# A change to a kernel

A Trainium2 kernel in Tile. Each change is traced through the code before it is run; then its result is given, and at the end why.

## The inputs

From the reference program:

~~~python
D_MODEL = 2048
BATCH = 1
SEQ = 512
DEPTH = 2
CHUNK = 64
Q_BLOCK = 128
ROPE_THETA = 500000.0
NORM_EPS = 1e-6
NEG_INF = -1e30
PLE_DIM = 256
HEAD_DIM = 128
A_HEADS = 6
A_Q_RANK = 384
A_KV_RANK = 256
A_NOPE = 128
A_ROPE = 64
A_V = 128
A_WIDTH = A_HEADS * A_V
B_HEADS = 5
B_WIDTH = B_HEADS * HEAD_DIM
IDX_HEADS = 8
IDX_DIM = 64
TOPK_MAX = 256
C_HEADS = 5
C_QK = 64
C_V = 128
C_WIDTH = C_HEADS * C_V
D_MIX = A_WIDTH + B_WIDTH + C_WIDTH
IN_SPLITS = (A_Q_RANK, A_KV_RANK, A_ROPE, A_WIDTH,
             B_WIDTH, B_WIDTH, B_WIDTH, IDX_HEADS * IDX_DIM, IDX_DIM, IDX_HEADS, B_WIDTH,
             C_HEADS * 2 * C_QK, C_HEADS * 2 * C_QK, C_WIDTH, C_WIDTH)
D_IN = sum(IN_SPLITS)
kernel_name = "hybrid_mla_dsa_diff_streaming_block"
_drawn_inputs = setup_inputs
def setup_inputs(seed: int = 0) -> dict:
    key = jax.random.key(seed)
    ks = jax.random.split(key, 20)
    f32 = jnp.float32
    nrm = lambda k, shape, sc: jax.random.normal(k, shape, f32) * sc
    x = nrm(ks[0], (BATCH, SEQ, D_MODEL), 1.0)
    p = nrm(ks[1], (DEPTH, BATCH, SEQ, PLE_DIM), 1.0)
    start = jax.random.randint(ks[2], (BATCH, 1), 0, 64, dtype=jnp.int32) * CHUNK
    positions = (start + jnp.arange(SEQ, dtype=jnp.int32)[None, :]).astype(jnp.int32)
    return {
        "x": x,
        "p": p,
        "positions": positions,
        "w_in": nrm(ks[3], (DEPTH, D_MODEL, D_IN), D_MODEL ** -0.5),
        "w_uq": nrm(ks[4], (DEPTH, A_Q_RANK, A_HEADS * (A_NOPE + A_ROPE)), A_Q_RANK ** -0.5),
        "w_ukv": nrm(ks[5], (DEPTH, A_KV_RANK, A_HEADS * (A_NOPE + A_V)), A_KV_RANK ** -0.5),
        "w_o": nrm(ks[6], (DEPTH, D_MIX, D_MODEL), D_MIX ** -0.5),
        "norm_g": 1.0 + nrm(ks[7], (DEPTH, D_MODEL), 0.02),
        "q_norm_g": 1.0 + nrm(ks[8], (DEPTH, A_Q_RANK), 0.02),
        "kv_norm_g": 1.0 + nrm(ks[9], (DEPTH, A_KV_RANK), 0.02),
        "lam_q1": nrm(ks[10], (DEPTH, C_QK), 0.1),
        "lam_k1": nrm(ks[11], (DEPTH, C_QK), 0.1),
        "lam_q2": nrm(ks[12], (DEPTH, C_QK), 0.1),
        "lam_k2": nrm(ks[13], (DEPTH, C_QK), 0.1),
        "subln_g": 1.0 + nrm(ks[14], (DEPTH, C_V), 0.02),
        "w_ple": nrm(ks[15], (DEPTH, PLE_DIM, D_MODEL), PLE_DIM ** -0.5),
        "w_pg": nrm(ks[16], (DEPTH, D_MODEL, D_MODEL), D_MODEL ** -0.5),
        "final_g": 1.0 + nrm(ks[17], (D_MODEL,), 0.02),
    }
def setup_inputs(seed=0):
    import zlib
    import numpy as np
    out = dict(_drawn_inputs(seed))
    spreads = {}
    factors = {'norm_g': 3.819,
     'q_norm_g': 8.0,
     'kv_norm_g': 8.0,
     'lam_q1': 3.705,
     'lam_k1': 5.165,
     'subln_g': 8.0,
     'final_g': 7.986,
     'lam_q2': 8.0,
     'lam_k2': 3.418}
    for name, (base, spread) in spreads.items():
        noise = np.random.default_rng([zlib.crc32(name.encode()), seed]).standard_normal(out[name].shape)
        drawn = base * np.exp(spread * noise) if base else spread * noise
        out[name] = __import__('jax').numpy.asarray(drawn.astype(out[name].dtype))
    for name, factor in factors.items():
        out[name] = (out[name] * factor).astype(out[name].dtype)
    return out
~~~

## The kernel

This version passes the check below.

~~~python
import math
from contextlib import ExitStack
import numpy as np
import concourse.bass as bass
import concourse.tile as tile
from concourse import mybir
from concourse.masks import make_identity
from concourse._compat import with_exitstack
F32 = mybir.dt.float32
F32R = mybir.dt.float32r
BF16 = mybir.dt.bfloat16
I32 = mybir.dt.int32
AF = mybir.ActivationFunctionType
ALU = mybir.AluOpType
AX = mybir.AxisListType
PSUM = bass.MemoryType.PSUM
DEPTH, SEQ, D = 2, 512, 2048
KT = D // 128
NB = SEQ // 128
PLE = 256
EPS = 1e-6
NEG = -1e30
TAKEN = -3e38
A_H, B_H, C_H, I_H = 6, 5, 5, 8
SC_A = 192 ** -0.5
SC_B = 128 ** -0.5
SC_C = 64 ** -0.5
LAM_INIT = [0.8 - 0.6 * math.exp(-0.3 * i) for i in range(DEPTH)]
O_CQ, O_CKV, O_KR, O_GA = 0, 384, 640, 704
O_QB = O_GA + 768
O_KB, O_VB = O_QB + 640, O_QB + 1280
O_QI = O_QB + 1920
O_KI = O_QI + 512
O_WI = O_KI + 64
O_GB = O_WI + 8
O_QC = O_GB + 640
O_KC, O_VC, O_GC = O_QC + 640, O_QC + 1280, O_QC + 1920
def rope_order():
    first, freq = [], []
    for r in (0, 2, 1, 3):
        for second in (0, 1):
            for i in range(8):
                freq.append(4 * i + r)
                first.append(1 - second)
    return np.array(freq), np.array(first)
FREQ, FIRST = rope_order()
PERM_A = np.where(FIRST == 1, FREQ, FREQ + 32)
PERM_B = np.concatenate([np.where(FIRST[:32] == 1, FREQ[:32] // 2, FREQ[:32] // 2 + 16), np.arange(32, 128)])
PERM_C = np.concatenate([np.where(FIRST[:16] == 1, FREQ[:16] // 4, FREQ[:16] // 4 + 8), np.arange(16, 64)])
PERM_C2 = np.concatenate([PERM_C, PERM_C + 64])
SWAP = [i ^ 8 for i in range(32)]
def in_tiles():
    t = {}
    for j in range(3):
        t["cq", j] = O_CQ + 128 * j + np.arange(128)
    for j in range(2):
        t["ckv", j] = O_CKV + 128 * j + np.arange(128)
    t["krki", 0] = np.concatenate([O_KR + PERM_A, O_KI + PERM_C])
    for j in range(4):
        t["qi", j] = O_QI + 128 * j + PERM_C2
    for j in range(A_H):
        t["ga", j] = O_GA + 128 * j + np.arange(128)
    for j in range(B_H):
        t["qb", j] = O_QB + 128 * j + PERM_B
        t["kb", j] = O_KB + 128 * j + PERM_B
        t["gb", j] = O_GB + 128 * j + np.arange(128)
    for j in range(C_H):
        t["qc", j] = O_QC + 128 * j + PERM_C2
        t["kc", j] = O_KC + 128 * j + PERM_C2
        t["gc", j] = O_GC + 128 * j + np.arange(128)
    t["vb", 0] = O_VB + np.arange(384)
    t["vb", 1] = np.concatenate([O_VB + 384 + np.arange(256), O_WI + np.arange(8)])
    t["vc", 0] = O_VC + np.arange(384)
    t["vc", 1] = O_VC + 384 + np.arange(256)
    return t
IN_TILES = in_tiles()
IN_GROUPS = [
    [("cq", 0), ("cq", 1), ("cq", 2), ("krki", 0)],
    [("ckv", 0), ("ckv", 1), ("qi", 0), ("qi", 1)],
    [("vb", 1)],
    [("vc", 0)],
    [("vc", 1)],
    [("vb", 0)],
    [("qi", 2), ("qi", 3), ("qc", 0), ("kc", 0)],
    [("qc", 1), ("kc", 1), ("qc", 2), ("kc", 2)],
    [("qc", 3), ("kc", 3), ("qc", 4), ("kc", 4)],
    [("qb", 0), ("kb", 0), ("qb", 1), ("kb", 1)],
    [("qb", 2), ("kb", 2), ("qb", 3), ("kb", 3)],
    [("qb", 4), ("kb", 4), ("ga", 0), ("ga", 1)],
    [("ga", 2), ("ga", 3), ("ga", 4), ("ga", 5)],
    [("gc", 0), ("gc", 1), ("gc", 2), ("gc", 3)],
    [("gc", 4), ("gb", 0), ("gb", 1), ("gb", 2)],
    [("gb", 3), ("gb", 4)],
]
GROUP_COLS = [np.concatenate([IN_TILES[x] for x in g]) for g in IN_GROUPS]
N_SLOTS = 59
N_RAW = 8
N_TMP = 5
SHARE = 0.55
GAP = object()
MIX_ORDER = list(range(0, 6)) + list(range(11, 16)) + list(range(6, 11))
class Stream:
    def __init__(self, shapes):
        self.off, o = [], 0
        for kt, cols in shapes:
            self.off.append((o, kt, cols))
            o += 128 * kt * cols
        self.size = o
S_IN = Stream([(2, len(c)) for c in GROUP_COLS for _ in range(8)])
S_D = Stream([(2, 512) for _ in range(32)])
S_PLE = Stream([(2, 512) for _ in range(4)])
S_UQ = Stream([(kt, 384) for _ in range(3) for kt in (2, 1)])
S_UKV = Stream([(2, n) for _ in range(3) for n in (384, 128)])
CC_NG, CC_QG, CC_KVG, CC_SUB, CC_FIN = 0, 32, 38, 42, 44
N_CC = 60
def host_arrays(inputs):
    a = {k: np.asarray(v) for k, v in inputs.items()}
    def chunks(w, cols):
        k = w.shape[0] // 128
        x = w[:, cols].reshape(k // 2, 2, 128, len(cols))
        return x.transpose(0, 2, 1, 3).reshape(-1)
    w_in = np.stack([np.concatenate([chunks(a["w_in"][i], c) for c in GROUP_COLS]) for i in range(DEPTH)])
    def square(w):
        return np.stack([np.concatenate([chunks(w[i], np.arange(512 * g, 512 * g + 512)) for g in range(4)])
                         for i in range(DEPTH)])
    order = np.concatenate([128 * m + np.arange(128) for m in MIX_ORDER])
    w_o = square(a["w_o"][:, order])
    w_pg = square(a["w_pg"])
    w_ple = square(a["w_ple"])
    uq, ukv = [], []
    for i in range(DEPTH):
        q, kv = [], []
        for j in range(3):
            h = (2 * j, 2 * j + 1)
            cols = np.concatenate([192 * x + np.arange(128) for x in h] + [192 * x + 128 + PERM_A for x in h])
            x = a["w_uq"][i][:, cols].reshape(3, 128, 384)
            q += [x[:2].transpose(1, 0, 2).reshape(-1), x[2].reshape(-1)]
            cols = np.concatenate([256 * h[0] + np.arange(128)] + [256 * x + 128 + np.arange(128) for x in h])
            kv += [chunks(a["w_ukv"][i], cols), chunks(a["w_ukv"][i], 256 * h[1] + np.arange(128))]
        uq.append(np.concatenate(q))
        ukv.append(np.concatenate(kv))
    def col(g):
        return g.reshape(-1, 128).T
    cc = np.concatenate([col(a["norm_g"]), col(a["q_norm_g"]), col(a["kv_norm_g"]), col(a["subln_g"]),
                         col(a["final_g"])], axis=1)
    lam = np.stack([a["lam_q1"], a["lam_k1"], a["lam_q2"], a["lam_k2"]], axis=1).reshape(1, DEPTH * 256)
    base = (500000.0 ** (np.arange(32) / 32.0)).astype(np.float32)
    inv = (np.float32(1.0) / base).astype(np.float32)
    rc = np.zeros((128, 8), np.float32)
    for half in range(2):
        s = slice(64 * half, 64 * half + 64)
        rc[s, 0] = inv[FREQ]
        rc[s, 1] = np.where(FIRST == 1, -1.0, 1.0)
    rc[:32, 2] = 1.0
    for half in range(2):
        rc[64 * half:64 * half + 16, 4] = 1.0
    rc[:, 3] = 1.0 - rc[:, 2]
    rc[:, 5] = 1.0 - rc[:, 4]
    c = np.ascontiguousarray
    return {
        "x": c(a["x"][0].T), "p": c(a["p"][:, 0].transpose(0, 2, 1)), "positions": c(a["positions"]),
        "w_in": w_in, "w_o": w_o, "w_pg": w_pg, "w_ple": w_ple,
        "w_uq": np.stack(uq), "w_ukv": np.stack(ukv), "cc": c(cc), "lam": c(lam), "rc": rc,
    }
@with_exitstack
def trunk(ctx: ExitStack, tc: tile.TileContext, t, out):
    nc = tc.nc
    PE, ACT, DVE, POOL = nc.tensor, nc.scalar, nc.vector, nc.gpsimd
    const = ctx.enter_context(tc.tile_pool(name="const", bufs=1))
    big = ctx.enter_context(tc.tile_pool(name="big", bufs=N_SLOTS))
    dram = ctx.enter_context(tc.tile_pool(name="dram", bufs=1, space=bass.MemoryType.DRAM))
    wts = ctx.enter_context(tc.tile_pool(name="wts", bufs=3))
    work = ctx.enter_context(tc.tile_pool(name="work", bufs=2))
    small = ctx.enter_context(tc.tile_pool(name="small", bufs=8))
    psum = ctx.enter_context(tc.tile_pool(name="psum", bufs=4, space=PSUM))
    def f32(ap):
        return ap.bitcast(F32)
    def slot(dt=F32):
        return big.tile([128, 512], dt, name="g", tag="g")
    def tmp():
        return work.tile([128, 512], F32, name="t", tag="t", bufs=N_TMP)
    def raw_slot(dt=F32):
        return big.tile([128, 512], dt, name="z", tag="z", bufs=N_RAW)
    def fetched():
        return work.tile([128, 512], F32, name="v", tag="v", bufs=2)
    def at():
        return psum.tile([128, 512], F32, name="at", tag="at")
    def pp():
        return psum.tile([128, 512], F32, name="pp", tag="pp")
    def sm(n=1):
        return small.tile([128, 4], F32, name="sm", tag="sm", bufs=16)[:, :n]
    identf = const.tile([128, 128], F32, name="identf")
    make_identity(nc, identf)
    identb = const.tile([128, 128], BF16, name="identb")
    DVE.tensor_copy(identb, identf)
    ones = const.tile([128, 2], F32R, name="ones")
    DVE.tensor_copy(ones, identf[:, 0:1].to_broadcast([128, 2]))
    DVE.tensor_scalar(ones, f32(ones), 0.0, 1.0, op0=ALU.mult, op1=ALU.add)
    maskb = const.tile([128, 64], BF16, name="maskb")
    DVE.memset(maskb, 0.0)
    DVE.memset(maskb[0:64], NEG)
    cc = const.tile([128, N_CC], F32, name="cc")
    nc.sync.dma_start(cc, t["cc"])
    rc = const.tile([128, 8], F32, name="rc")
    nc.sync.dma_start(rc, t["rc"])
    def split_into(hi, lo, src):
        ACT.activation(hi, src, AF.Copy)
        DVE.tensor_tensor(lo, src, f32(hi), op=ALU.subtract)
    TOP, LOW = slice(0, 64), slice(64, 128)
    def stack(y):
        res = []
        for a, b in ((TOP, LOW), (LOW, TOP)):
            o = slot(F32R)
            ACT.activation(o[a], y[a], AF.Copy)
            DVE.tensor_tensor(o[b], y[a], f32(o[a]), op=ALU.subtract)
            res.append(o)
        return res
    def twice(y, half, lo=None):
        a, b = (TOP, LOW) if half == 0 else (LOW, TOP)
        hi = slot(F32R)
        ACT.activation(hi[a], y[a], AF.Copy)
        ACT.activation(hi[b], y[a], AF.Copy)
        both = lo is None
        if both:
            lo = slot(F32R)
        DVE.tensor_tensor(lo[a], y[a], f32(hi[a]), op=ALU.subtract)
        if both:
            DVE.tensor_tensor(lo[b], y[a], f32(hi[a]), op=ALU.subtract)
        return hi, lo
    def split(src):
        hi, lo = slot(F32R), slot(F32R)
        split_into(hi, lo, src)
        return hi, lo
    acc = const.tile([128, 512], F32, name="acc")
    def add_square(src, first):
        if first:
            ACT.activation(acc, src, AF.Square)
        else:
            s = tmp()
            ACT.activation(s, src, AF.Square)
            POOL.tensor_tensor(acc, acc, s, op=ALU.add)
    def col_sums(parts):
        ps = at()
        for b in range(NB):
            for n, s in enumerate(parts):
                PE.matmul(ps[:, 2 * b:2 * b + 2], s[:, 128 * b:128 * b + 128], ones, start=(n == 0), stop=(n == 1))
        return ps[:, 0:2 * NB:2]
    def rsqrt(dst, src, n, size):
        DVE.tensor_scalar(dst[:, :n], src, 1.0 / size, EPS, op0=ALU.mult, op1=ALU.add)
        ACT.activation(dst[:, :n], dst[:, :n], AF.Sqrt)
        DVE.reciprocal(dst[:, :n], dst[:, :n])
    def spread(cols):
        ps = at()
        for b in range(NB):
            PE.transpose(ps[:, 128 * b:128 * b + 128], cols[:, b:b + 1].to_broadcast([128, 128]), identf)
        return ps
    def chunk(name, layer, stream, idx, gcols=None):
        off, kt, cols = stream.off[idx]
        raw = wts.tile([128, 1024], F32, name="wr", tag="wr")[:, :kt * cols]
        src = t[name]
        nc.sync.dma_start(raw, bass.AP(tensor=src.tensor, offset=src.offset + layer * stream.size + off,
                                       ap=[[kt * cols, 128], [1, kt * cols]]))
        res = []
        for k in range(kt):
            r = raw[:, k * cols:(k + 1) * cols]
            hi = wts.tile([128, 512], F32R, name="wh", tag="wh", bufs=4)[:, :cols]
            lo = wts.tile([128, 512], F32R, name="wl", tag="wl", bufs=4)[:, :cols]
            if gcols is None:
                ACT.activation(hi, r, AF.Copy)
                DVE.tensor_tensor(lo, r, f32(hi), op=ALU.subtract)
            else:
                g = gcols[k]
                ACT.activation(hi, r, AF.Copy, scale=g)
                DVE.scalar_tensor_tensor(lo, r, g, f32(hi), op0=ALU.mult, op1=ALU.subtract)
            res.append((hi, lo))
        return res
    def mm3(ps, l, r, start, stop):
        PE.matmul(ps, l[0], r[0], start=start, stop=False)
        PE.matmul(ps, l[0], r[1], start=False, stop=False)
        PE.matmul(ps, l[1], r[0], start=False, stop=stop)
    def mm2(ps, q, qs, hi, lo, n, half, start, stop):
        a = TOP if half == 0 else LOW
        PE.matmul(ps, q[:, qs], hi[:, :n], start=start, stop=False)
        PE.matmul(ps, q[a, qs], lo[a, :n], start=False, stop=stop)
    def mm_us(n):
        return max(0.107, n * 0.000422)
    def cut(x, s):
        return (x[0][:, s], x[1][:, s])
    streams, done = [], set()
    class Side:
        def __init__(self, gen, share):
            self.gen, self.share, self.budget, self.need, self.alive = gen, share, 0.0, None, True
            streams.append(self)
        def step(self):
            if not self.alive or (self.need is not None and self.need not in done):
                return False
            self.need = None
            got = next(self.gen, None)
            if got is None:
                self.alive = False
                return False
            if got is GAP:
                return False
            if isinstance(got, tuple):
                self.need = got
                return True
            self.budget -= got
            return True
    def pump(us):
        for s in streams:
            s.budget = min(s.budget + s.share * us, 4.0)
            while s.budget > 0 and s.step():
                pass
    def finish(key):
        while key not in done:
            for s in list(streams):
                s.step()
    def products(ps, src, us, load, one):
        nm = len(ps)
        for c in range(8):
            w = load(c)
            if c < 7:
                for k in range(2):
                    for m in range(nm):
                        one(m, w[k], src(2 * c + k), c == 0 and k == 0, False)
                    pump(3 * nm * us)
            else:
                for m in range(nm):
                    for k in range(2):
                        one(m, w[k], src(2 * c + k), False, k == 1)
                    if m % 2:
                        pump(12 * us)
            yield c
        yield ps
    def group_t(name, layer, stream, first, nm, src, gcol=None):
        ps = [pp() for _ in range(nm)]
        def load(c):
            g = None if gcol is None else [cc[:, gcol + 2 * c + k:gcol + 2 * c + k + 1] for k in range(2)]
            return chunk(name, layer, stream, first + c, g)
        def one(m, w, x, start, stop):
            mm3(ps[m], cut(w, slice(128 * m, 128 * m + 128)), x, start, stop)
        yield from products(ps, src, 0.216, load, one)
    def group_tok(name, layer, stream, first, n, src, gcol):
        ps = [pp() for _ in range(NB)]
        def load(c):
            return chunk(name, layer, stream, first + c, [cc[:, gcol + 2 * c + k:gcol + 2 * c + k + 1] for k in range(2)])
        def one(b, w, x, start, stop):
            mm3(ps[b][:, :n], cut(x, slice(128 * b, 128 * b + 128)), w, start, stop)
        yield from products(ps, src, mm_us(n), load, one)
    hs = {}
    def input_tile(k):
        while len(hs) < min(k + 4, KT):
            j = len(hs)
            tag = ("e", "th", "tl")[j // 2 % 3]
            raw = work.tile([128, 1280], F32, name="x", tag=tag, bufs=1)
            nc.sync.dma_start(raw[:, :1024].rearrange("p (k n) -> p k n", k=2),
                              t["x"][128 * j:128 * j + 256, :].rearrange("(k p) n -> p k n", k=2))
            for i in range(2):
                hs[j + i] = split(raw[:, 512 * i:512 * i + 512])
            for i in range(2):
                add_square(raw[:, 512 * i:512 * i + 512], j + i == 0)
        return hs[k]
    lam_c = const.tile([128, DEPTH], F32, name="lam_c")
    sub_c = const.tile([128, DEPTH], F32, name="sub_c")
    def lambdas():
        lamv = slot()
        nc.sync.dma_start(lamv, bass.AP(tensor=t["lam"].tensor, offset=t["lam"].offset, ap=[[0, 128], [1, 512]]))
        for i in range(DEPTH):
            d = sm(4)
            junk = slot()
            for j in range(2):
                o = 256 * i + 128 * j
                DVE.scalar_tensor_tensor(junk[:, :64], lamv[:, o:o + 64], 1.0, lamv[:, o + 64:o + 128],
                                         op0=ALU.mult, op1=ALU.mult, accum_out=d[:, j:j + 1])
            ACT.activation(d[:, 2:4], d[:, 0:2], AF.Exp)
            DVE.tensor_tensor(lam_c[:, i:i + 1], d[:, 2:3], d[:, 3:4], op=ALU.subtract)
            DVE.tensor_scalar(lam_c[:, i:i + 1], lam_c[:, i:i + 1], LAM_INIT[i], None, op0=ALU.add)
            DVE.tensor_scalar(sub_c[:, i:i + 1], cc[:, CC_SUB + i:CC_SUB + i + 1], 1.0 - LAM_INIT[i], None,
                              op0=ALU.mult)
    cosA = const.tile([128, 512], F32, name="cosA")
    sinA = const.tile([128, 512], F32, name="sinA")
    def angles():
        posi = work.tile([128, 512], I32, name="posi", tag="e", bufs=1)
        nc.sync.dma_start(posi, bass.AP(tensor=t["positions"].tensor, offset=t["positions"].offset,
                                        ap=[[0, 128], [1, 512]]))
        ang = slot()
        DVE.tensor_copy(ang, posi)
        DVE.tensor_scalar(ang, ang, rc[:, 0:1], None, op0=ALU.mult)
        magic = 1.5 * 2.0 ** 23
        for r, quarter in ((sinA, 0.0), (cosA, 0.25)):
            n = slot()
            DVE.tensor_scalar(n, ang, 1.0 / (2 * math.pi), quarter, op0=ALU.mult, op1=ALU.add)
            DVE.tensor_scalar(n, n, magic, magic, op0=ALU.add, op1=ALU.subtract)
            DVE.scalar_tensor_tensor(r, n, -6.28125, ang, op0=ALU.mult, op1=ALU.add)
            DVE.scalar_tensor_tensor(r, n, -1.93500518798828125e-3, r, op0=ALU.mult, op1=ALU.add)
            DVE.scalar_tensor_tensor(r, n, -3.0199159819567529e-7, r, op0=ALU.mult, op1=ALU.add)
            if quarter:
                DVE.tensor_scalar(r, r, math.pi / 2, None, op0=ALU.add)
            DVE.tensor_scalar(r, r, 3.1415925, -3.1415925, op0=ALU.min, op1=ALU.max)
            ACT.activation(r, r, AF.Sin)
        DVE.tensor_scalar(sinA, sinA, rc[:, 1:2], None, op0=ALU.mult)
    def table(kind, R):
        m = 2 if kind == "b" else 4
        c = work.tile([128, 512], F32, name="cos", tag="cos", bufs=1)
        s = work.tile([128, 512], F32, name="sin", tag="sin", bufs=1)
        DVE.tensor_scalar(c, cosA, rc[:, m:m + 1], rc[:, m + 1:m + 2], op0=ALU.mult, op1=ALU.add)
        DVE.tensor_tensor(c, c, R, op=ALU.mult)
        DVE.scalar_tensor_tensor(s, sinA, rc[:, m:m + 1], R, op0=ALU.mult, op1=ALU.mult)
        return c, s
    def rope(src, cs, rows=slice(0, 128), eng=POOL):
        a, b = tmp(), tmp()
        DVE.stream_shuffle(b[rows], src[rows], SWAP)
        eng.tensor_tensor(a[rows], src[rows], cs[0][rows], op=ALU.mult)
        POOL.tensor_tensor(b[rows], b[rows], cs[1][rows], op=ALU.mult)
        POOL.tensor_tensor(a[rows], a[rows], b[rows], op=ALU.add)
        return a
    BO = [128 * (i * (i + 1) // 2) for i in range(NB)]
    KO = [0, 512, 896, 1152]
    def soft(ps, n, scale, e):
        st = sm(4)
        DVE.tensor_reduce(st[:, 0:1], ps[:, :n], op=ALU.max, axis=AX.X)
        DVE.tensor_scalar(st[:, 1:2], st[:, 0:1], -scale, None, op0=ALU.mult)
        ACT.activation(e, ps[:, :n], AF.Exp, bias=st[:, 1:2], scale=scale, accum_out=st[:, 2:3])
        DVE.reciprocal(st[:, 3:4], st[:, 2:3])
        return st[:, 3:4]
    def causal(ps, i):
        PE.matmul(ps[:, 128 * i + 64:128 * i + 128], identb, maskb, start=False, stop=True)
    def attend(probs, v):
        th = work.tile([128, 1280], F32R, name="th", tag="th", bufs=1)
        tl = work.tile([128, 1280], F32R, name="tl", tag="tl", bufs=1)
        for kb in range(NB):
            n = 128 * (NB - kb)
            ps = at()
            for i in range(kb, NB):
                PE.transpose(ps[:, 128 * (i - kb):128 * (i - kb) + 128],
                             probs[:, BO[i] + 128 * kb:BO[i] + 128 * kb + 128], identf)
            split_into(th[:, KO[kb]:KO[kb] + n], tl[:, KO[kb]:KO[kb] + n], ps[:, :n])
            yield 0.107 * (NB - kb)
        yield GAP
        po = at()
        for kb in range(NB):
            s = slice(KO[kb], KO[kb] + 128 * (NB - kb))
            mm3(po[:, 128 * kb:], v(kb), (th[:, s], tl[:, s]), kb == 0, kb == NB - 1)
        attend.po = po
        yield 1.8
    def new_probs():
        return work.tile([128, 1280], F32, name="e", tag="e", bufs=1)
    h = None
    for L in range(DEPTH):
        done.clear()
        streams.clear()
        ng = CC_NG + 16 * L
        rcol = const.tile([128, 4], F32, name=f"rcol{L}")
        R = work.tile([128, 512], F32, name="R", tag="R", bufs=1)
        tabA = (cosA, sinA)
        tab = {}
        z = {}
        get_h = input_tile if L == 0 else h.__getitem__
        def factors():
            rsqrt(rcol, col_sums(split(acc)), 4, D)
            yield
            ACT.activation(R, spread(rcol), AF.Copy)
            tab["c"] = table("c", R)
            yield
        vdram = {k: dram.tile([128, NB, 640], F32, name=k + "_d", tag=k + "_d") for k in ("vb", "vc")}
        odram = {}
        raw = {}
        keys = {}
        wi = None
        def take(nm):
            nonlocal wi
            kind, j = nm
            if kind in ("vb", "vc"):
                c0, n = (0, 384) if j == 0 else (384, 256)
                for b in range(NB):
                    r = tmp()
                    ACT.activation(r[:, :n], z[nm][b][:, :n], AF.Copy, scale=rcol[:, b:b + 1])
                    nc.gpsimd.dma_start(vdram[kind][:, b, c0:c0 + n], r[:, :n])
                if nm == ("vb", 1):
                    wi = const.tile([128, NB, 8], F32, name=f"wi{L}")
                    for b in range(NB):
                        DVE.tensor_scalar(wi[:, b], z[nm][b][:, 256:264], rcol[:, b:b + 1], None, op0=ALU.mult)
            elif kind in ("ga", "gb", "gc"):
                gate(kind, j)
            else:
                raw[nm] = raw_slot()
                ACT.activation(raw[nm], z[nm], AF.Copy)
            done.add(nm)
        def value_parts(kind, x):
            r = fetched()
            nc.sync.dma_start(r.rearrange("p (b d) -> p b d", b=NB), vdram[kind][:, :, 128 * x:128 * x + 128])
            p = split(r)
            return lambda kb: cut(p, slice(128 * kb, 128 * kb + 128))
        def put_out(m, po):
            o = tmp()
            ACT.activation(o, po, AF.Copy)
            odram[m] = dram.tile([128, 512], F32, name=f"o{m}_d", tag=f"o{m}_d")
            nc.gpsimd.dma_start(odram[m], o)
            done.add(("out", m))
        def latents(kind, n, size, res):
            zs = [raw.pop((kind, j)) for j in range(n)]
            total = slot()
            for j in range(n):
                DVE.tensor_tensor(zs[j], zs[j], R, op=ALU.mult)
                s = tmp() if j else total
                ACT.activation(s, zs[j], AF.Square)
                if j:
                    POOL.tensor_tensor(total, total, s, op=ALU.add)
            yield GAP
            parts = split(total)
            yield GAP
            r = sm(4)
            rsqrt(r, col_sums(parts), 4, size)
            yield 0.9
            yield GAP
            rb = spread(r)
            for j in range(n):
                DVE.tensor_tensor(zs[j], zs[j], rb, op=ALU.mult)
                res.append(split(zs[j]))
            yield 0.5
        def shared_keys():
            y = raw.pop(("krki", 0))
            DVE.tensor_tensor(y[TOP], y[TOP], R[TOP], op=ALU.mult)
            y1 = rope(y, tabA, TOP)
            keys["r"] = twice(y1, 0)
            yield GAP
            y2 = rope(y, tab["c"], LOW)
            keys["i"] = twice(y2, 1)
            done.add(("keys", 0))
        def mla():
            cq, ckv = [], []
            yield ("cq", 2)
            yield from latents("cq", 3, 384, cq)
            yield ("krki", 0)
            yield from shared_keys()
            yield ("ckv", 1)
            yield from latents("ckv", 2, 256, ckv)
            yield GAP
            kr = keys["r"]
            for j in range(3):
                g = [cc[:, CC_QG + 3 * L + k:CC_QG + 3 * L + k + 1] for k in range(3)]
                w = chunk("w_uq", L, S_UQ, 2 * j, g[:2]) + chunk("w_uq", L, S_UQ, 2 * j + 1, g[2:])
                q = []
                for m in range(3):
                    ps = at()
                    for k in range(3):
                        mm3(ps, cut(w[k], slice(128 * m, 128 * m + 128)), cq[k], k == 0, k == 2)
                    q.append(split(ps) if m < 2 else stack(rope(ps, tabA, eng=DVE)))
                    yield 1.95
                g = [cc[:, CC_KVG + 2 * L + k:CC_KVG + 2 * L + k + 1] for k in range(2)]
                def nope_key(w):
                    ps = at()
                    for k in range(2):
                        mm3(ps, cut(w[k], slice(0, 128)), ckv[k], k == 0, k == 1)
                    return split(ps)
                w = chunk("w_ukv", L, S_UKV, 2 * j, g)
                kn = nope_key(w)
                yield 1.3
                vp = []
                for b2 in range(2):
                    ps = at()
                    for b in range(2):
                        bs = slice(128 * (2 * b2 + b), 128 * (2 * b2 + b) + 128)
                        for k in range(2):
                            mm3(ps[:, 256 * b:256 * b + 256], cut(ckv[k], bs), cut(w[k], slice(128, 384)),
                                k == 0, k == 1)
                    vp.append(split(ps))
                    yield 1.3
                for x in range(2):
                    if x:
                        kn = nope_key(chunk("w_ukv", L, S_UKV, 2 * j + 1, g))
                        yield 1.3
                    yield GAP
                    probs = new_probs()
                    for i in range(NB):
                        n = 128 * (i + 1)
                        ps = at()
                        qs = slice(128 * i, 128 * i + 128)
                        mm3(ps[:, :n], cut(q[x], qs), cut(kn, slice(0, n)), True, False)
                        mm2(ps[:, :n], q[2][x], qs, kr[0], kr[1], n, x, False, False)
                        causal(ps, i)
                        e = probs[:, BO[i]:BO[i] + n]
                        r = soft(ps, n, SC_A, e)
                        DVE.tensor_scalar(e, e, r, None, op0=ALU.mult)
                        yield 5 * mm_us(n)
                    yield GAP
                    def v(kb, x=x):
                        o = 256 * (kb % 2) + 128 * x
                        return cut(vp[kb // 2], slice(o, o + 128))
                    yield from attend(probs, v)
                    put_out(2 * j + x, attend.po)
        bias, score = {}, {}
        def indexer():
            yield ("vb", 1)
            yield ("keys", 0)
            ki = keys["i"]
            for x in range(I_H):
                if x % 2 == 0:
                    yield ("qi", x // 2)
                    q = stack(rope(raw.pop(("qi", x // 2)), tab["c"]))
                    yield GAP
                for i in range(1, NB):
                    n = 128 * (i + 1)
                    ps = at()
                    qs = slice(128 * i, 128 * i + 128)
                    mm2(ps[:, :n], q[x % 2], qs, ki[0], ki[1], n, x % 2, True, True)
                    rl = tmp()
                    ACT.activation(rl[:, :n], ps[:, :n], AF.Relu)
                    if x == 0:
                        score[i] = slot()
                        DVE.tensor_scalar(score[i][:, :n], rl[:, :n], wi[:, i, x:x + 1], None, op0=ALU.mult)
                    else:
                        DVE.scalar_tensor_tensor(score[i][:, :n], rl[:, :n], wi[:, i, x:x + 1], score[i][:, :n],
                                                 op0=ALU.mult, op1=ALU.add)
                    yield 2 * mm_us(n)
            done.add(("score", 0))
        def choose():
            yield ("score", 0)
            for i in range(1, NB):
                DVE.memset(score[i][0:64, 128 * i + 64:128 * i + 128], NEG)
            for _ in range(16):
                for i in range(1, NB):
                    n = 128 * (i + 1)
                    top = small.tile([128, 8], F32, name="top", tag="top", bufs=4)
                    DVE.max(top, score[i][:, :n])
                    DVE.match_replace(score[i][:, :n], top, score[i][:, :n], TAKEN)
                yield 2.7
            allowed = work.tile([128, 1152], BF16, name="bias", tag="bias", bufs=1)
            for i in range(1, NB):
                n = 128 * (i + 1)
                bias[i] = allowed[:, BO[i] - 128:BO[i] - 128 + n]
                DVE.tensor_scalar(bias[i][:, :n], score[i][:, :n], 0.5 * TAKEN, NEG, op0=ALU.is_gt, op1=ALU.mult)
            done.add(("bias", 0))
        csum = const.tile([128, 4 * C_H], F32, name=f"csum{L}")
        def diff_needs(x):
            return [("kc", x), ("vc", 0 if x < 3 else 1)]
        def diff_ready(x):
            q = stack(rope(raw.pop(("qc", x)), tab["c"]))
            y = rope(raw.pop(("kc", x)), tab["c"])
            kl = slot(F32R)
            return q, [twice(y, c, kl)[0] for c in range(2)], kl, value_parts("vc", x)
        def diff_probs(x, ops, probs):
            q, k, kl, _ = ops
            for i in range(NB):
                n = 128 * (i + 1)
                qs = slice(128 * i, 128 * i + 128)
                e = probs[:, BO[i]:BO[i] + n]
                e2 = tmp()[:, :n]
                rr = []
                for c in range(2):
                    ps = at()
                    mm2(ps[:, :n], q[c], qs, k[c], kl, n, c, True, False)
                    causal(ps, i)
                    rr.append(soft(ps, n, SC_C, (e, e2)[c]))
                DVE.tensor_scalar(e2, e2, rr[1], lam_c[:, L:L + 1], op0=ALU.mult, op1=ALU.mult)
                DVE.scalar_tensor_tensor(e, e, rr[0], e2, op0=ALU.mult, op1=ALU.subtract)
                yield 4 * mm_us(n)
        def diff_end(x, po):
            s = tmp()
            ACT.activation(s, po, AF.Square)
            parts = split(s)
            put_out(11 + x, po)
            return parts
        def diff_after(x, parts):
            DVE.tensor_copy(csum[:, 4 * x:4 * x + 4], col_sums(parts))
            if x == C_H - 1:
                rsqrt(csum, csum, 4 * C_H, 128)
                done.add(("csum", 0))
        def dsa_needs(x):
            return [("bias", 0), ("kb", x), ("vb", 0 if x < 3 else 1)]
        def dsa_ready(x):
            if x == 0:
                tab["b"] = table("b", R)
            q = split(rope(raw.pop(("qb", x)), tab["b"]))
            k = split(rope(raw.pop(("kb", x)), tab["b"]))
            return q, k, None, value_parts("vb", x)
        def dsa_probs(x, ops, probs):
            q, k = ops[:2]
            for i in range(NB):
                n = 128 * (i + 1)
                qs = slice(128 * i, 128 * i + 128)
                ps = at()
                mm3(ps[:, :n], cut(q, qs), cut(k, slice(0, n)), True, False)
                if i == 0:
                    causal(ps, i)
                else:
                    PE.matmul(ps[:, :n], identb, bias[i][:, :n], start=False, stop=True)
                e = probs[:, BO[i]:BO[i] + n]
                r = soft(ps, n, SC_B, e)
                DVE.tensor_scalar(e, e, r, None, op0=ALU.mult)
                yield 3 * mm_us(n) + n * 0.000422
        def dsa_end(x, po):
            put_out(6 + x, po)
        def heads():
            c = (diff_needs, diff_ready, diff_probs, diff_end, diff_after)
            b = (dsa_needs, dsa_ready, dsa_probs, dsa_end, lambda x, r: None)
            todo = [(c, x) for x in range(C_H)] + [(b, x) for x in range(B_H)]
            ops, after = None, None
            for n, (f, x) in enumerate(todo):
                if ops is None:
                    for key in f[0](x):
                        yield key
                    ops = f[1](x)
                    for _ in range(3):
                        yield GAP
                probs = new_probs()
                yield from f[2](x, ops, probs)
                if after is not None:
                    after()
                    yield 0.9
                yield GAP
                here, ops = ops, None
                yield from attend(probs, here[3])
                po = attend.po
                parts = f[3](x, po)
                after = lambda f=f, x=x, parts=parts: f[4](x, parts)
                if n + 1 < len(todo):
                    g, y = todo[n + 1]
                    if all(key in done for key in g[0](y)):
                        ops = g[1](y)
                yield GAP
            after()
        def mixers():
            yield from mla()
            yield from indexer()
            yield from heads()
        mixed = {}
        def gate(kind, x):
            m = {"ga": 0, "gb": 6, "gc": 11}[kind] + x
            s = tmp()
            DVE.tensor_tensor(s, z[kind, x], R, op=ALU.mult)
            ACT.activation(s, s, AF.Silu)
            finish(("out", m))
            o = fetched()
            nc.sync.dma_start(o, odram[m])
            if kind == "gc":
                finish(("csum", 0))
                rb = spread(csum[:, 4 * x:4 * x + 4])
                DVE.tensor_tensor(o, o, rb, op=ALU.mult)
                DVE.scalar_tensor_tensor(o, o, sub_c[:, L:L + 1], s, op0=ALU.mult, op1=ALU.mult)
            else:
                POOL.tensor_tensor(o, o, s, op=ALU.mult)
            hi, lo = (raw_slot if m in (9, 10) else slot)(F32R), (raw_slot if m in (8, 9, 10) else slot)(F32R)
            split_into(hi, lo, o)
            mixed[m] = (hi, lo)
        fac = factors()
        Side(mixers(), SHARE)
        Side(choose(), 0.7)
        for gi, names in enumerate(IN_GROUPS):
            if names[0][0] in ("vb", "vc"):
                gen = group_tok("w_in", L, S_IN, 8 * gi, len(IN_TILES[names[0]]), get_h, ng)
            else:
                gen = group_t("w_in", L, S_IN, 8 * gi, len(names), get_h, ng)
            for got in gen:
                if gi == 0 and L == 0 and got == 2:
                    angles()
                if gi == 0 and L == 0 and got == 4:
                    lambdas()
                if gi == 0 and got in (5, 6):
                    next(fac)
            if names[0][0] in ("vb", "vc"):
                z[names[0]] = got
            else:
                z.update(zip(names, got))
            for nm in names:
                take(nm)
        if L == 0:
            h = [hs[k] for k in range(KT)]
        mix = [mixed[m] for m in MIX_ORDER]
        pl = [work.tile([128, 1280], F32R, name="th", tag="th", bufs=1),
              work.tile([128, 1280], F32R, name="tl", tag="tl", bufs=1)]
        def embedding(g):
            if g == 0:
                for k in range(2):
                    r = tmp()
                    nc.sync.dma_start(r, t["p"][L, 128 * k:128 * k + 128, :])
                    split_into(pl[0][:, 512 * k:512 * k + 512], pl[1][:, 512 * k:512 * k + 512], r)
            w = chunk("w_ple", L, S_PLE, g)
            res = []
            for m in range(4):
                ps = at()
                for k in range(2):
                    s = slice(512 * k, 512 * k + 512)
                    mm3(ps, cut(w[k], slice(128 * m, 128 * m + 128)), (pl[0][:, s], pl[1][:, s]), k == 0, k == 1)
                res.append(ps)
            return res
        for g in range(4):
            for ps in group_t("w_o", L, S_D, 8 * g, 4, mix.__getitem__):
                if g == 3 and ps == 4:
                    ple = embedding(0)
            for m in range(4):
                k = 4 * g + m
                r = tmp()
                POOL.tensor_tensor(r, f32(h[k][0]), f32(h[k][1]), op=ALU.add)
                DVE.tensor_tensor(r, ps[m], r, op=ALU.add)
                split_into(h[k][0], h[k][1], r)
        mixed = mix = None
        new = []
        for g in range(4):
            for ps in group_t("w_pg", L, S_D, 8 * g, 4, h.__getitem__):
                if g and ps == 1:
                    ple = embedding(g)
            for m in range(4):
                k = 4 * g + m
                last = L == DEPTH - 1
                s, r = tmp(), slot() if last else tmp()
                ACT.activation(s, ps[m], AF.Sigmoid)
                DVE.tensor_tensor(s, s, ple[m], op=ALU.mult)
                POOL.tensor_tensor(r, f32(h[k][0]), f32(h[k][1]), op=ALU.add)
                DVE.tensor_tensor(r, r, s, op=ALU.add)
                add_square(r, k == 0)
                new.append(r if last else split(r))
        h = new
    rcol = const.tile([128, 4], F32, name="rcolF")
    rsqrt(rcol, col_sums(split(acc)), 4, D)
    R = work.tile([128, 512], F32, name="R", tag="R", bufs=1)
    ACT.activation(R, spread(rcol), AF.Copy)
    for k in range(KT):
        DVE.scalar_tensor_tensor(h[k], h[k], cc[:, CC_FIN + k:CC_FIN + k + 1], R, op0=ALU.mult, op1=ALU.mult)
        nc.sync.dma_start(out[128 * k:128 * k + 128, :], h[k])
def kernel(**inputs):
    import concourse.bacc as _bacc
    from concourse.bass_utils import run_bass_kernel_spmd as _run
    nc = _bacc.Bacc("TRN2", target_bir_lowering=False, num_devices=1)
    arrays, aps = {}, {}
    for name, a in host_arrays(inputs).items():
        arrays[f"in_{name}_dram"] = a
        aps[name] = nc.dram_tensor(f"in_{name}_dram", a.shape, mybir.dt.from_np(a.dtype), kind="ExternalInput").ap()
    out = nc.dram_tensor("out_0_dram", (D, SEQ), F32, kind="ExternalOutput").ap()
    with tile.TileContext(nc, schedule_with_timeline_sim=True) as tc:
        trunk(tc, aps, out)
    r = _run(nc, [arrays], core_ids=[0])
    return np.ascontiguousarray(r.results[0]["out_0_dram"].T).reshape(1, SEQ, D)
~~~

## The check

Each version is built for the chip and then run in the instruction-level simulator with its race detector on. The run must end, and the outputs must be finite and agree with the reference within bounds. A version can fail by a data race, a semaphore race, a deadlock, NaN or inf, wrong values, a read of memory that it has not written, or a refusal by the build. The simulator fills memory that was never written with NaN and refuses most reads of bytes that still belong to an earlier tile. Tile gives a tile its slot at its first write; tiles of one tag take their slots in the order in which the code first writes them, while other ready work may be reordered; a deadlock over slots is found when the kernel is built.

## Change 1, to the kernel above

~~~diff
--- before.py
+++ after.py
@@ -82,12 +82,12 @@
     [("vc", 1)],
     [("vb", 0)],
     [("qi", 2), ("qi", 3), ("qc", 0), ("kc", 0)],
-    [("qc", 1), ("kc", 1), ("qc", 2), ("kc", 2)],
-    [("qc", 3), ("kc", 3), ("qc", 4), ("kc", 4)],
+    [("ga", 0), ("ga", 1), ("qc", 1), ("kc", 1)],
+    [("qc", 2), ("kc", 2), ("qc", 3), ("kc", 3)],
+    [("ga", 2), ("ga", 3), ("qc", 4), ("kc", 4)],
     [("qb", 0), ("kb", 0), ("qb", 1), ("kb", 1)],
-    [("qb", 2), ("kb", 2), ("qb", 3), ("kb", 3)],
-    [("qb", 4), ("kb", 4), ("ga", 0), ("ga", 1)],
-    [("ga", 2), ("ga", 3), ("ga", 4), ("ga", 5)],
+    [("ga", 4), ("ga", 5), ("qb", 2), ("kb", 2)],
+    [("qb", 3), ("kb", 3), ("qb", 4), ("kb", 4)],
     [("gc", 0), ("gc", 1), ("gc", 2), ("gc", 3)],
     [("gc", 4), ("gb", 0), ("gb", 1), ("gb", 2)],
     [("gb", 3), ("gb", 4)],
@@ -96,7 +96,7 @@
 N_SLOTS = 59
 N_RAW = 8
 N_TMP = 5
-SHARE = 0.55
+SHARE, SHARE_HEADS = 0.55, 0.25
 GAP = object()
 MIX_ORDER = list(range(0, 6)) + list(range(11, 16)) + list(range(6, 11))
 class Stream:
@@ -723,29 +723,37 @@
         def mixers():
             yield from mla()
             yield from indexer()
+            main.share = SHARE_HEADS
             yield from heads()
-        mixed = {}
+        gated = {}
         def gate(kind, x):
             m = {"ga": 0, "gb": 6, "gc": 11}[kind] + x
             s = tmp()
             DVE.tensor_tensor(s, z[kind, x], R, op=ALU.mult)
             ACT.activation(s, s, AF.Silu)
             finish(("out", m))
-            o = fetched()
-            nc.sync.dma_start(o, odram[m])
+            r = fetched()
+            nc.sync.dma_start(r, odram[m])
+            o = slot()
             if kind == "gc":
                 finish(("csum", 0))
-                rb = spread(csum[:, 4 * x:4 * x + 4])
-                DVE.tensor_tensor(o, o, rb, op=ALU.mult)
+                DVE.tensor_tensor(o, r, spread(csum[:, 4 * x:4 * x + 4]), op=ALU.mult)
                 DVE.scalar_tensor_tensor(o, o, sub_c[:, L:L + 1], s, op0=ALU.mult, op1=ALU.mult)
             else:
-                POOL.tensor_tensor(o, o, s, op=ALU.mult)
-            hi, lo = (raw_slot if m in (9, 10) else slot)(F32R), (raw_slot if m in (8, 9, 10) else slot)(F32R)
-            split_into(hi, lo, o)
-            mixed[m] = (hi, lo)
+                POOL.tensor_tensor(o, r, s, op=ALU.mult)
+            gated[m] = o
+        mixed = []
+        def mix(k):
+            while len(mixed) < min(k + 5, KT):
+                j = len(mixed)
+                f = raw_slot if j < 4 else slot
+                hi, lo = f(F32R), f(F32R)
+                split_into(hi, lo, gated.pop(MIX_ORDER[j]))
+                mixed.append((hi, lo))
+            return mixed[k]
         fac = factors()
-        Side(mixers(), SHARE)
-        Side(choose(), 0.7)
+        main = Side(mixers(), SHARE)
+        Side(choose(), 0.37)
         for gi, names in enumerate(IN_GROUPS):
             if names[0][0] in ("vb", "vc"):
                 gen = group_tok("w_in", L, S_IN, 8 * gi, len(IN_TILES[names[0]]), get_h, ng)
@@ -766,7 +774,6 @@
                 take(nm)
         if L == 0:
             h = [hs[k] for k in range(KT)]
-        mix = [mixed[m] for m in MIX_ORDER]
         pl = [work.tile([128, 1280], F32R, name="th", tag="th", bufs=1),
               work.tile([128, 1280], F32R, name="tl", tag="tl", bufs=1)]
         def embedding(g):
@@ -785,7 +792,7 @@
                 res.append(ps)
             return res
         for g in range(4):
-            for ps in group_t("w_o", L, S_D, 8 * g, 4, mix.__getitem__):
+            for ps in group_t("w_o", L, S_D, 8 * g, 4, mix):
                 if g == 3 and ps == 4:
                     ple = embedding(0)
             for m in range(4):
@@ -794,7 +801,7 @@
                 POOL.tensor_tensor(r, f32(h[k][0]), f32(h[k][1]), op=ALU.add)
                 DVE.tensor_tensor(r, ps[m], r, op=ALU.add)
                 split_into(h[k][0], h[k][1], r)
-        mixed = mix = None
+        mixed = None
         new = []
         for g in range(4):
             for ps in group_t("w_pg", L, S_D, 8 * g, 4, h.__getitem__):
~~~

### Trace

1. The diff, in order.
- `IN_GROUPS`: groups 7 to 12 are reshuffled; `ga` moves forward to groups 7, 9 and 11. Touches tag `z` (8 slots), PSUM `pp`, `GROUP_COLS`.
- `SHARE_HEADS = 0.25`: a new constant, no memory.
- `mixers`: `main.share = SHARE_HEADS` after the indexer.
- `gate`: reads odram through `r = fetched()` (tag `v`), result in one `slot()` (tag `g`), kept in `gated[m]`.
- `mix(k)`: lazy split of gated tiles, first four pairs in `z`, the rest in `g`.
- `main = Side(...)`; choose's share 0.7 becomes 0.37.
- The list `mix` is removed, `group_t` gets the function, and `mixed = None` replaces the double reset.

2. Group contents. Are all tiles present once? ga0,1 in 7; ga2,3 in 9; ga4,5 in 11; qc/kc 1 in 7, 2 and 3 in 8, 4 in 9; qb/kb 0,1 in 10, 2 in 11, 3 and 4 in 12. There are six groups of four before and after, so 16 groups of the same widths. Host data and `S_IN` both derive from `GROUP_COLS`, so the offsets agree.

3. Names. `main` is assigned in `trunk` and read inside the generator `mixers`, whose body first runs at a later `pump`. `main` is bound by then. Layer 1 rebinds it with share 0.55. `mix` reads `mixed` and `gated` as closure cells; `mixed = None` comes after the last w_o group has been emitted.

4. Can `finish` spin for ever on a key? Gate ga0 needs ("out",0), which needs cq, krki and ckv (groups 0 and 1): present. gc0 in group 13 needs ("out",11) and ("csum",0). The latter comes after head n=5's probabilities, needing kc4, vc1, kb0, vb0 and bias. kb0 arrives in group 10 and kc4 in group 9; bias comes from `choose`, which `finish` also steps. gb4 needs kb4, from group 12. In each group q is listed before k, so `raw.pop(("qc", x))` finds its tile. No key is missing.

5. Tag `z`: does a take write a ninth live raw tile? One full transposed group pumps 16 times 2.59 us, 41.5 us. Up to group 6 nothing changes: the mla stream needs about 71 us at 0.55 and ends during group 6, then the indexer consumes qi0 and qi1 and waits for qi2. After group 6 the live raws are qi2, qi3, qc0, kc0: 4.
Group 7: the rest of the indexer costs 3.9 us, met from a budget of up to 4. Then share 0.25 applies and head 0 pops qc0, kc0. The take adds qc1, kc1: 2 live. Group 8 pops them and adds four: 4 live. Group 9 offers up to 4 + 10.4 us at about 6.1 per head, so heads 2 and 3 are popped; the take adds qc4, kc4. Even with head 3 still unpopped that is 4.

6. B heads depend on bias. `choose` costs 16 × 2.7 = 43.2 us; 0.37 gives 15.4 per group plus a saved 4, so it ends near the end of group 9 or early in group 10. Group 10 adds qb0, kb0, qb1, kb1: 4, or 6 with a late head 4. Group 11 pops at least head 5 and adds qb2, kb2: at most 4 to 6. Group 12 has time for one more head and adds four. For nine to be live, only one B head may have been popped by the end of group 12 (10 − 2 = 8 still fits), so even that fits. GAP steps cost a pump but the budget is retained up to 4. Margin remains.

7. Tag `g`, 59 slots, `h` holding 32. A pass of the earlier `mixed` scheme at exactly 32 + 27 = 59, with `keys` and `score` still in dictionaries, shows that release follows the last accessor. Middle: group 9 holds 32 + 3 scores + 4 gated + 7 of the head (q 2, k 2, kl 1, value 2) + 2 `parts`, 48; with the next head's 7 it is 55. By group 11 the scores are gone: 32 + 6 gated + 6 of a B head + 6 of the next, 50. After group 14 there are 14 gated: 32 + 14 + 12 = 58 even when two B heads overlap, and by then the heads have nearly ended. The last gate, after `finish(("out", 10))`, gives 32 + 16 = 48.

8. `mix`. First trip, `mix(0)`: j = 0 to 4; j = 0..3 write 8 `z` tiles, with every raw already read since all `out` keys are done. j = 4 writes two `g` tiles: 32 + 12 gated + 2 = 46. General count while j is written: 32 + (16 − j) + 2(j − 3) = 42 + j. Middle, j = 9: 51. Last, j = 15: 57. This fits in 59. For g = 1..3, `len(mixed)` is 16, so no new tile is made and `mixed[k]` is returned. Every `gated` key exists, from m = 0..15. Order: `mixed[j]` is head `MIX_ORDER[j]`, the same order as the rows of `w_o` on the host.

9. w_pg: old h 32 plus new 24 after three groups: 56. The mixed pairs had their last read in w_o group 3, so they are free. Layer 1's cq raws take `z` slots after those reads.

10. The gate's small tags. `s` is one `tmp` of 5 held across `finish`; rope takes two more. `r` holds one of two `v` slots across `finish(("csum", 0))`; `value_parts` uses one at a time and its read is emitted at once. Both spans existed before, and csum is now normally done. `spread` uses one `at` bank; the only suspended holder is `po`. Take-time `pp` tiles number four and side streams use none.

11. Operands. `DVE.tensor_tensor(o, r, spread(...))` has one PSUM input, which the Trainium skill's PSUM page allows (at most one). `POOL.tensor_tensor(o, r, s)` is all SBUF, and GpSimd must not touch PSUM. `o` is fully written before the scalar_tensor_tensor and before `split_into`. The arithmetic is that of the earlier form, so values are unchanged. The DRAM tile is written by `put_out` before the gate reads it, and Tile orders the pair.

12. SBUF space: `N_SLOTS`, `N_RAW` and all other pool sizes are unchanged, and no tag is added. No growth.

13. Weighing. The riskiest new access is the set of `mix` pairs written into `g` beside unreleased gated tiles; `gated.pop(MIX_ORDER[j])` with the first eight tiles in `z` keeps the peak at 57 of 59. Second is the slower head share against the 8 raw slots, with room in the hand count. No wait, name or operand was found broken, so the forecast is a pass, with remaining doubt in the pump timing.

Verdict before the run: it passes the check (chance of passing: 88 in 100).

### Result

The version passed the check.

## Why change 1 passed

A near version deadlocked:

~~~text
DeadlockException: Deadlock detected!
Tile cos_16016 (needed by I-16018, InstTensorScalarPtr from kernel.py::406) is waiting for a slot of tag 'cos' (without tag= or offset=, a tile's tag is its name) of pool 'work' (bufs=1); all of that tag's slots are held by cos_10749.
Tile t_8403 (needed by I-8404, InstTensorTensor from kernel.py::801) is waiting for a slot of tag 't' (without tag= or offset=, a tile's tag is its name) of pool 'work' (bufs=5); all of that tag's slots are held by t_8102, t_8107, t_8112, t_8117, t_8398.
[cut]
~~~

From that version to this one:

~~~diff
--- before.py
+++ after.py
@@ -747,5 +747,5 @@
             while len(mixed) < min(k + 5, KT):
                 j = len(mixed)
-                f = raw_slot if j < 2 else slot
+                f = raw_slot if j < 4 else slot
                 hi, lo = f(F32R), f(F32R)
                 split_into(hi, lo, gated.pop(MIX_ORDER[j]))
~~~

The place that the near version's line touches is `mix(k)`, where every gated tile in tag `g` becomes a pair while its source is still held. The pairs stay until the last `w_o` group reads them, and `h` holds 32 slots throughout.

With `f = raw_slot if j < 4 else slot`, writing pair j from j = 4 on needs 32 + (16 − j) + 2(j − 3) = 42 + j slots. The last pair reaches 57 of the 59 in `N_SLOTS`. The first four pairs fill exactly the 8 slots of tag `z`, whose raw tiles have already been read.

With `j < 2` the count is 46 + j. At j = 14, `hi` takes slot 59 and `lo` needs a 60th. The gated source cannot be released before the subtraction that writes `lo`, and no pair is released before the fourth `w_o` group.

The printed message does not name tag `g`; its middle is cut. It fits, though: `t_8403` waits behind five `t` tiles, four of them evenly spaced in id. They are likely the four residual tiles of the first `w_o` group, whose PSUM sums never finish. The `cos` wait is likely downstream, in layer 1. The deciding rule, that a slot is freed only after its tile's last accessor, comes from the code's lifetimes and Tile's slot allocation.

On a chip. No chip run of this version is shown, and a pass in the simulator leaves that open.

The trace in hindsight. The forecast was right. Step 8 decided it, and its 46, 51 and 57 recount correctly; the near version's one changed line confirms that this place was the critical one.

Two false statements, both harmless. Step 6: "near the end of group 9 or early in group 10". The scores are complete only at about the third pump of group 7, so `choose` has the 4 saved, about 12.5 us from the rest of that group and 15.3 from group 8. It needs about 11.4 us more and ends about three quarters of the way through group 9, not in group 10. Step 6: "For nine to be live, only one B head may have been popped". One popped leaves 8, so more than 8 requires none popped.

The pass settles the doubt about pump timing in step 13 for this schedule.

To carry over. When tiles are converted lazily into pairs kept for later groups, count the slots at every trip with the source still held beside both halves, and check that the tiles diverted to another tag keep the last trips below the pool's limit.
